# A change to a kernel

A Trainium2 kernel in raw Bass. Each change is traced through the code before it is run; then its result is given, and at the end why.

## The inputs

From the reference program:

~~~python
D_MODEL = 1024
BATCH = 1
SEQ = 512
DEPTH = 2
DEC_BATCH = 8
DEC_SEQ = 4
PAST_LEN = 2048
PAGE_SIZE = 128
N_EVEN = (DEPTH + 1) // 2
N_ODD = DEPTH // 2
HEAD_DIM = 64
A_HEADS = 8
A_KV_HEADS = 2
A_GROUP = A_HEADS // A_KV_HEADS
A_Q_W = A_HEADS * HEAD_DIM
A_KV_W = A_KV_HEADS * HEAD_DIM
WINDOW = 128
N_BUCKETS = 32
MAX_DISTANCE = 128
SG_GROUPS = 4
SG_GROUP_DIM = 128
SG_WIDTH = SG_GROUPS * SG_GROUP_DIM
CHUNK = 128
IN_EVEN = A_Q_W + 2 * A_KV_W + 2 * SG_WIDTH
MIX_EVEN = A_Q_W + SG_WIDTH
C_WIDTH = 512
CONV_WIDTH = 3
MLA_HEADS = 8
NOPE_DIM = 64
ROPE_DIM = 32
V_DIM = 64
Q_LORA = 768
KV_LORA = 256
ROPE_THETA = 10000.0
MLA_BLOCK = 128
IN_ODD = 3 * C_WIDTH + Q_LORA + KV_LORA + ROPE_DIM
MIX_ODD = C_WIDTH + MLA_HEADS * V_DIM
D_FF = 2816
EPS = 1e-6
NEG = -1e30
kernel_name = 'hybrid_swa_sgu_conv_mla_decoder_step'
~~~

The reference program's inputs, by name, type and shape:

~~~text
x_prompt: float32 [1, 512, 1024]
x_sample: float32 [8, 4, 1024]
cache_swa_k: float32 [1, 8, 128, 2, 64]
cache_swa_v: float32 [1, 8, 128, 2, 64]
state_conv: float32 [1, 8, 2, 512]
cache_mla_ckv: float32 [1, 160, 128, 256]
cache_mla_kpe: float32 [1, 160, 128, 32]
page_table: int32 [8, 16]
rel_bias: float32 [32, 8]
ffn1_norm: float32 [2, 1024]
ffn1_w_gate: float32 [2, 1024, 2816]
ffn1_w_up: float32 [2, 1024, 2816]
ffn1_w_down: float32 [2, 2816, 1024]
mix_norm: float32 [2, 1024]
ffn2_norm: float32 [2, 1024]
ffn2_w_gate: float32 [2, 1024, 2816]
ffn2_w_up: float32 [2, 1024, 2816]
ffn2_w_down: float32 [2, 2816, 1024]
even_w_in: float32 [1, 1024, 1792]
even_w_out: float32 [1, 1024, 1024]
attn_sinks: float32 [1, 8]
sgu_ln_g: float32 [1, 512]
sgu_ln_b: float32 [1, 512]
sgu_w: float32 [1, 4, 128, 128]
sgu_b: float32 [1, 4, 128]
odd_w_in: float32 [1, 1024, 2592]
odd_w_out: float32 [1, 1024, 1024]
conv_w: float32 [1, 3, 512]
mla_q_norm: float32 [1, 768]
mla_w_uq: float32 [1, 768, 768]
mla_kv_norm: float32 [1, 256]
mla_w_uk: float32 [1, 256, 8, 64]
mla_w_uv: float32 [1, 256, 8, 64]
final_norm: float32 [1024]
~~~

## The kernel

This version passes the check below. Parts that the changes do not touch are left out, as marked.

~~~python
from contextlib import ExitStack
import numpy as np
import concourse.bass as bass
from concourse import mybir
F32 = mybir.dt.float32
F32R = mybir.dt.float32r
I32 = mybir.dt.int32
ACT = mybir.ActivationFunctionType
ALU = mybir.AluOpType
AX = mybir.AxisListType.X
P = 128
D = 1024
SEQ = 512
DB, DS = 8, 4
NS = DB * DS
T = SEQ + NS
TH = T // 2
DT = D // P
# ... lines 19 to 25 left out
GROUP = 4
WIN = 128
# ... lines 28 to 51 left out
EVEN_IN = 14
K_TILE, V_TILE, Q_TILE, U_TILE = 4, 5, 6, 10
UNITS = ((1, 0), (2, 0), (0, None), (1, 1), (2, 1), ("sample", None), (3, 0), (3, 1))
SAMPLE = 5
FIRST_UNIT = 8
ODD_IN = 3 * CT + QT + KT + 1
# ... lines 58 to 72 left out
def decoder_step(nc, d):
    ctx = ExitStack()
    with ctx:
# ... lines 76 to 97 left out
        gate = place("gate", [P, T])
# ... lines 99 to 105 left out
        ident = place("ident", [P, P])
# ... lines 107 to 120 left out
        mix_hi = put("mix_hi", [P, DT, T], F32R)
        mix_lo = put("mix_lo", [P, DT, T], F32R)
# ... lines 123 to 125 left out
        v_cache = put("v_cache", [P, DB, P])
# ... lines 127 to 163 left out
        v_new = put("v_new", [DS, DB, P])
        prob_s = at("prob_s", [P, 2, WIN + DS], F32, rms.manual_sbuf_range[0])
        o_s = put("o_s", [P, 2, P])
        prob_st = put("prob_st", [P, 2, P])
        prob_st2 = put("prob_st2", [DS, 2, P])
# ... lines 169 to 225 left out
        for s, t in enumerate((mix_hi, mix_lo)):
# ... lines 227 to 241 left out
        ps = ctx.enter_context(nc.psum_tensor("ps", [P, 8, 512], F32))
# ... lines 243 to 289 left out
        mix_done = sem("mix_done")
# ... lines 291 to 307 left out
        swa_biased = sem("swa_biased")
# ... lines 309 to 311 left out
        swa_turned = sem("swa_turned")
        swa_copied = sem("swa_copied")
# ... lines 314 to 363 left out
        def unit_heads(k):
            n, pair = UNITS[k]
            if k == SAMPLE:
                return range(2)
            return range(HEADS) if n == 0 else range(GROUP * pair, GROUP * (pair + 1))
        def unit_view(k, t3d):
            return t3d[:].rearrange("p h (a k) -> p (h a) k", a=2) if UNITS[k][0] == 0 else t3d[:]
# ... lines 371 to 373 left out
        S_EVEN, S_ODD = START["even"], START["odd"]
        EVEN_OUT, ODD_UQ = S_EVEN + EVEN_IN, S_ODD + ODD_IN
        ODD_OUT = ODD_UQ + HEADS
        LAST_G, LAST_U = S_EVEN + SGT, S_EVEN + 2 * SGT
# ... lines 378 to 384 stand in the diff
        SWA_TILES, SGU_TILES = list(range(GROUP)), list(range(GROUP, DT))
        CONV_TILES, MLA_TILES = list(range(CT)), list(range(CT, DT))
        TURN_ORDER = [(j, i) for j in range(BLOCKS) for i in range(j, BLOCKS)]
# ... lines 388 to 457 left out
        def _(sp):
# ... lines 459 to 474 left out
            def load_matrix(start, w, first=0, end=None):
                for t in range(first, w.shape[0] if end is None else end):
# ... lines 477 to 483 left out
            sp.dma_start(d["o_kc"], d["k_nat"][:, DS:WIN]).then_inc(copied, 16)
            sp.dma_start(d["o_vc"], d["v_nat"][:, DS:WIN]).then_inc(copied, 16)
            load_matrix(EVEN_OUT, d["even_out"])
# ... lines 487 to 509 left out
        def _(pe):
            def panel(n, slot, rhs_hi, rhs_lo, tiles, wait_input=None, m=P, begin=True, end=True, token_halves=(0, 1), stop=None, first=False):
                if begin:
                    if not first:
                        pe.wait_ge(w_lo_done, n + 1)
                    if not (isinstance(n, int) and n < 2):
                        pe.wait_ge(acc_read, n - 1)
                for t in tiles:
                    if wait_input is not None:
                        wait_input(t)
                    hi, lo = w_hi[slot][:, t * m:(t + 1) * m], w_lo[slot][:, t * m:(t + 1) * m]
                    for w, r, one in ((hi, rhs_hi, 0), (hi, rhs_lo, 1), (lo, rhs_hi, 2)):
                        for a in token_halves:
                            last = pe.matmul(acc[slot][0:m, a, 0:TH], w, r[:, t, a * TH:(a + 1) * TH],
                                             start=(begin and t == tiles[0] and one == 0),
                                             stop=((end if stop is None else stop) and t == tiles[-1] and one == 2))
                if end:
                    last.then_inc(panel_done, 1)
# ... lines 528 to 539 left out
            def ffn(start, f, norm):
                for c in range(CHUNKS):
# ... lines 542 to 544 left out
                    if c == 0:
# ... lines 546 to 551 left out
                        panel(n0, n0 % 2, hx_hi, hx_lo, range(DT), split_input, first=(f == 0))
                        if f:
                            stats(sumsq_steps(norm))
                        panel(n0 + 1, (n0 + 1) % 2, hx_hi, hx_lo, range(DT))
# ... lines 556 to 559 left out
                    with pe.Fori(i0, FT) as i:
                        for s in range(2):
                            panel(n0 + 2 * i + s, (n0 + s) % 2, hx_hi, hx_lo, range(DT))
# ... lines 563 to 567 left out
                    panel(n1, n1 % 2, hid_hi, hid_lo, range(FT), hidden)
                    panel(n1 + 1, (n1 + 1) % 2, hid_hi, hid_lo, range(FT))
                    with pe.Fori(1, DT // 2) as i:
                        for s in range(2):
                            panel(n1 + 2 * i + s, (n1 + s) % 2, hid_hi, hid_lo, range(FT))
            def mixer_out_begin(start, tiles, pieces, which=(0, 1)):
                pe.wait_ge(mix_done, pieces)
                for t in which:
                    panel(start + t, (start + t) % 2, mix_hi, mix_lo, tiles, end=False)
            def mixer_out(start, early, late, pieces, token_halves=(0, 1)):
                pe.wait_ge(mix_done, pieces)
                for t in range(2):
                    panel(start + t, (start + t) % 2, mix_hi, mix_lo, late, begin=False, token_halves=token_halves)
                for t in range(2, DT):
                    panel(start + t, (start + t) % 2, mix_hi, mix_lo, early + late)
# ... lines 583 to 585 left out
            def turn_g(tt):
                rows = P if tt < BLOCKS else NS
                if tt == 0:
                    pe.wait_ge(gelu_done, SGT)
                    pe.wait_ge(rms_done, stat(1))
                if tt == 2:
                    pe.wait_ge(shift_done, 2)
                if tt >= 4:
                    pe.wait_ge(v_ln_read, tt - 3)
                for g in range(SGT):
                    last = pe.transpose(ps[0:rows, 4 + tt % 4, g * P:(g + 1) * P], pre[:, g, tt * P:tt * P + rows], ident[:])
                last.then_inc(g_turned, 1)
            def gate_matmul(g):
                b0 = 2 * (g % 2)
                if g == 0:
                    pe.wait_ge(acc_read, EVEN_OUT - 1)
                    pe.wait_ge(v_ln_done, 5)
                if g == 1:
                    pe.wait_ge(v_tok_done, 2)
                if g >= 2:
                    pe.wait_ge(mix_ready, g - 1)
                for c in range(BLOCKS):
                    pe.matmul(ps[:, b0, c * P:(c + 1) * P], v_ln[:, c, g * P:(g + 1) * P], sgu_w[:, g, :], start=True, stop=True)
                pe.matmul(ps[:, b0 + 1, 0:NS], v_ln[0:NS, 4, g * P:(g + 1) * P], sgu_ws[:, g, :], start=True, stop=True)\
                  .then_inc(gate_sum, 1)
# ... lines 611 to 620 left out
            def turn_v():
                pe.wait_ge(acc_read, S_EVEN + V_TILE + 1)
                pe.wait_ge(v_ln_read, 3)
                for n in range(BLOCKS):
                    last = pe.transpose(ps[:, 6, n * P:(n + 1) * P], pre[:, V_TILE, n * P:(n + 1) * P], ident[:])
                last.then_inc(v_turned, 1)
            def turn_v_new():
                pe.wait_ge(acc_read, EVEN_OUT)
                for b in range(DB):
                    last = pe.transpose(ps[0:DS, 2 + b // 4, (b % 4) * P:(b % 4 + 1) * P],
                                        pre[:, V_TILE, SEQ + b * DS:SEQ + (b + 1) * DS], ident[:])
                last.then_inc(v_turned, 1)
            def unit_score(k):
                n = UNITS[k][0]
                if k + FIRST_UNIT < EVEN_IN:
                    pe.wait_ge(acc_read, S_EVEN + FIRST_UNIT + k)
                if k == 0:
                    pe.wait_ge(v_ln_read, 5)
# ... lines 639 to 645 stand in the diff
                    for b in range(DB):
                        r = NS * (b % 4)
                        pe.matmul(ps[r:r + NS, 4 + b // 4, 0:WIN], q_bd[:, b, :], k_cache[:, b, :], start=True, stop=True)
                        last = pe.matmul(ps[r:r + NS, 4 + b // 4, WIN:WIN + DS], q_bd[:, b, :],
                                         pre[:, K_TILE, SEQ + b * DS:SEQ + (b + 1) * DS], start=True, stop=True)
                else:
                    keys_from = max(n - 1, 0) * WIN
                    wide = (n + 1) * WIN - keys_from
                    for i in range(len(unit_heads(k))):
                        if n == 0:
                            r, tile = HD * (i // GROUP), Q_TILE + i % GROUP
                        else:
                            r, tile = HD * (i // 2), Q_TILE + 2 * UNITS[k][1] + i % 2
                        at0 = 4 * 512 + i * wide
                        last = pe.matmul(ps_flat[:, at0:at0 + wide], pre[r:r + HD, tile, n * WIN:(n + 1) * WIN],
                                         pre[r:r + HD, K_TILE, keys_from:(n + 1) * WIN], start=True, stop=True)
                last.then_inc(swa_scored, 1)
# ... lines 663 to 669 stand in the diff
                for part in range(2):
                    if k == SAMPLE:
                        for g in range(2):
# ... lines 673 to 679 stand in the diff
                            src = p[:, part * GROUP + i, :] if n == 0 else p[:, i, part * WIN:(part + 1) * WIN]
                            last = pe.transpose(ps[:, 6 - part, i * WIN:(i + 1) * WIN], src, ident[:])
                    last.then_inc(swa_turned, 1)
            def unit_values(k):
                n, pair = UNITS[k]
                pe.wait_ge(swa_copied, 2 * (k + 1))
# ... lines 686 to 696 stand in the diff
                                         prob_t_of(k)[:, kv, :, :], start=True, stop=True)
                else:
                    for part in range(2):
                        for kv in range(2):
                            last = pe.matmul(ps[kv * HD:(kv + 1) * HD, 7, pair * 2 * WIN:(pair + 1) * 2 * WIN],
                                             v_tok[:, n - 1 + part, kv * HD:(kv + 1) * HD],
                                             prob_t_of(k)[:, part, 2 * kv:2 * kv + 2, :], start=(part == 0), stop=(part == 1))
                last.then_inc(swa_out, 1)
            def turn_sample():
                pe.wait_ge(o_s_copied, 1)
                for g in range(2):
                    last = pe.transpose(ps[:, 7, (2 + g) * P:(3 + g) * P], o_s[:, g, :], ident[:])
# ... lines 709 to 717 stand in the diff
                for t in range(EVEN_IN):
                    n = S_EVEN + t
                    k = t - FIRST_UNIT
                    if k < 0:
# ... lines 722 to 730 stand in the diff
                    if t == 0:
                        stats(sumsq_steps(1))
                        pe.wait_ge(even_landed, EVEN_LOADS)
                    if t == 1:
# ... lines 735 to 739 left out
                        turn_g(2)
                        turn_g(3)
                    if t == SGT + 2:
                        turn_g(4)
# ... lines 744 to 766 stand in the diff
                for c in range(KT):
                    last = pe.matmul(ps[:, 4 + p % 2, :], w_uk[:, c, p * P:(p + 1) * P], ckv[:, c, 0:SEQ],
                                     start=(c == 0), stop=(c == KT - 1))
                last.then_inc(kf_ready, 1)
# ... lines 771 to 779 left out
            def mla_score(h, first=0, end=BLOCKS):
# ... lines 781 to 784 left out
                for k in range(first, end):
# ... lines 786 to 790 left out
            def mla_turn(h, k):
# ... lines 792 to 797 left out
                for n, (j, i) in enumerate(TURN_ORDER[4 * k:4 * k + 4]):
                    last = pe.transpose(ps[:, 3, n * P:(n + 1) * P], p_mla[:, i * (i + 1) // 2 + j, :], ident[:])
                last.then_inc(mla_turned, 1)
            def mla_values(h):
                if h == 0:
                    pe.wait_ge(vm_done, BLOCKS)
                if h >= 2:
                    pe.wait_ge(mix_done, MLA_PIECE + h - 1)
# ... lines 806 to 818 left out
            def absorb_turn():
                pe.wait_ge(absorb_copied, 2)
                for g in range(2):
                    for j in range(2):
                        pe.transpose(ps[0:QK, 3, (2 * j + g) * P:(2 * j + g + 1) * P], qt[:, g, j * QK:(j + 1) * QK], ident[:])
                    pe.transpose(ps[0:NOPE, 6, g * P:(g + 1) * P], qt[:, g, 2 * QK:KV_LORA], ident[:])
                    for c in range(KT):
                        last = pe.transpose(ps[:, 7, (2 * c + g) * P:(2 * c + g + 1) * P], qt[:, g, c * P:(c + 1) * P], ident[:])
                last.then_inc(qa_ready, 1)
            def turn_new():
                pe.wait_ge(qa_done, 1)
                for c in range(KT):
                    last = pe.transpose(ps[0:NS, 6, c * P:(c + 1) * P], ckv[:, c, SEQ:T], ident[:])
# ... lines 832 to 840 left out
            def turn_new_probs():
                pe.wait_ge(new_exp, GROUPS)
                for g in range(GROUPS):
                    last = pe.transpose(ps[0:NS, 7, g * P:(g + 1) * P], p_n[:, g, :], ident[:])
# ... lines 845 to 867 left out
            def turn_row(r):
# ... lines 869 to 875 left out
                for k in range(4):
                    last = pe.transpose(ps[:, 6, k * P:(k + 1) * P], p_s[:, k * PAGE:(k + 1) * PAGE], ident[:])
# ... lines 878 to 888 left out
            def turn_latents(g):
                pe.wait_ge(o_tok_done, g + 1)
                pe.wait_ge(s_copied, min(ROWS * (g + 1) + 1, ALL_ROWS))
                for c in range(KT):
                    last = pe.transpose(ps[:, 6, c * P:(c + 1) * P], o_acc[g][:, c * P:(c + 1) * P], ident[:])
                last.then_inc(o_turned, 1)
            def out_begin(t):
                n = ODD_OUT + t
                pe.wait_ge(mix_done, MLA_PIECE + HEADS)
                panel(n, n % 2, mix_hi, mix_lo, CONV_TILES, end=False)
                panel(n, n % 2, mix_hi, mix_lo, MLA_TILES, begin=False, end=False, token_halves=(0,), stop=True)
# ... lines 900 to 932 left out
            def odd():
                def split_input(t):
                    pe.wait_ge(hx_done, 4 * DT + t + 1)
                for t in range(ODD_IN):
                    n = S_ODD + t
                    panel(n, n % 2, hx_hi, hx_lo, range(DT), split_input if t == 0 else None)
# ... lines 939 to 943 left out
                for h in range(HEADS):
# ... lines 945 to 947 left out
                    panel(n, n % 2, cq_hi, cq_lo, range(QT), split_cq if h == 0 else None)
# ... lines 949 to 973 left out
                mixer_out(ODD_OUT, CONV_TILES, MLA_TILES, EVEN_PIECES + ODD_PIECES, token_halves=(1,))
# ... lines 975 to 982 left out
        def _(act):
            def split_hi(n, slot, cols):
# ... lines 985 to 987 left out
                act.activation(w_hi[slot][:, 0:cols], raw[slot][:, 0:cols], ACT.Copy).then_inc(w_hi_done, 1)
# ... lines 989 to 997 left out
            def input_hi(norm, m):
                act.activation(tile_of(hx_hi, m), tile_of(x, m), ACT.Copy, scale=gains[:, norm, bass.ds(m, 1)])\
                   .then_inc(hx_hi_done, 1)
            def first_tile():
# ... lines 1002 to 1006 left out
                act.activation(halves(gate[:]), acc_of(0), ACT.Copy).then_inc(acc_read, 1)
# ... lines 1008 to 1012 left out
                act.activation(halves(up[:]), acc_of(1), ACT.Copy).then_inc(acc_read, 1)
                act.wait_ge(first_scaled, 1)
                act.activation(silu[:], gate[:], ACT.Silu).then_inc(silu_done, 1)
                act.wait_ge(prod_ready, 1)
                act.activation(hid_hi[:, 0, :], prod[:], ACT.Copy).then_inc(hid_hi_done, 1)
            def ffn(start, f, norm):
                for c in range(CHUNKS):
                    n0 = start + c * (2 * FT + DT)
                    h0 = (f * CHUNKS + c) * FT
                    def tile(i, cols):
                        split_hi(n0 + 2 * i + 2, n0 % 2, cols)
                        act.wait_ge(acc_read, n0 + 2 * i + 1)
                        act.activation(silu[:], gate[:], ACT.Silu).then_inc(silu_done, 1)
                        split_hi(n0 + 2 * i + 3, (n0 + 1) % 2, cols)
                        act.wait_ge(prod_ready, h0 + i + 1)
                        act.activation(tile_of(hid_hi, i), prod[:], ACT.Copy).then_inc(hid_hi_done, 1)
# ... lines 1029 to 1049 left out
            def mixer_out(start, norm):
                for m in range(DT):
                    split_next(start + m)
                    act.wait_ge(acc_read, start + m + 1)
                    input_hi(norm + 1, m)
            def mix_upper(out, src, ready, count):
                act.wait_ge(ready, count)
                act.activation(out, src, ACT.Copy).then_inc(mix_hi_done, 1)
            def unit_exps(k):
                c0 = unit_cols(k).start
                act.wait_ge(swa_max, k + 1)
                if k == SAMPLE:
                    rows = [prob_s[:, g, :] for g in range(2)]
                else:
                    rows = [unit_view(k, prob[k % 2])[:, i, :] for i in range(len(unit_heads(k)))]
                for i, p in enumerate(rows):
                    act.activation(p, p, ACT.Exp, bias=nmax[:, c0 + i:c0 + i + 1], accum_out=rsum[:, c0 + i:c0 + i + 1])
                act.activation(esink[:, c0:c0 + len(rows)], dsink[:, c0:c0 + len(rows)], ACT.Exp).then_inc(swa_exp, 1)
            def unit_copies(k):
# ... lines 1069 to 1081 stand in the diff
                    act.wait_ge(o_s_turned, 1)
                    for kv in range(2):
                        r = kv * HD
                        last = act.activation(mix_hi[r:r + HD, 0:GROUP, SEQ:T].rearrange("p h (b t) -> p b h t", b=DB),
                                              ps[r:r + HD, 7, 2 * P:4 * P].rearrange("p (b g h t) -> p b g h t", b=DB, g=2, h=GROUP)[:, :, kv],
                                              ACT.Copy)
                    last.then_inc(mix_hi_done, 1)
                else:
                    tiles = slice(0, GROUP) if n == 0 else slice(2 * pair, 2 * pair + 2)
                    mix_upper(mix_hi[:, tiles, n * WIN:(n + 1) * WIN],
                              ps[:, 7, tiles.start * WIN:tiles.stop * WIN].rearrange("p (h q) -> p h q", q=WIN), swa_out, k + 1)
            def copy_sample():
                act.wait_ge(swa_out, SAMPLE + 1)
                act.activation(o_s[:].rearrange("p g c -> p (g c)"), ps[:, 7, 0:2 * P], ACT.Copy).then_inc(o_s_copied, 1)
# ... lines 1096 to 1098 left out
            def gate_upper(g):
                mix_upper(mix_hi[:, GROUP + g, :], (up if g % 2 else prod)[:], mix_ready, g + 1)
            def even():
                for t in range(EVEN_IN):
# ... lines 1103 to 1112 left out
                    if t == 1:
                        act.wait_ge(shift_ready, 1)
                        act.activation(shift[:].rearrange("p g t -> p (g t)"), ps[:, 6, :], ACT.Copy).then_inc(shift_done, 1)
                        act.activation(shift_s[:].rearrange("p g t -> p (g t)"), ps[:, 7, 0:SGT * NS], ACT.Copy).then_inc(shift_done, 1)
                    if t == SGT + 3:
                        act.wait_ge(v_turned, 1)
                        act.activation(v_tok[:].rearrange("p n c -> p (n c)"), ps[:, 6, :], ACT.Copy).then_inc(v_tok_done, 1)
                    k = t - FIRST_UNIT + 1
                    if k >= 2:
                        unit_copies(k - 2)
# ... lines 1123 to 1127 left out
                    if 2 <= k < EVEN_IN - FIRST_UNIT:
                        unit_upper(k - 2)
                    if 0 <= k < EVEN_IN - FIRST_UNIT:
                        unit_exps(k)
# ... lines 1132 to 1150 stand in the diff
                    n = S_ODD + t
                    if t == 0:
                        root(stat(4), D)
                    if n == CKV0 + 1:
                        root(stat(4) + 1, Q_LORA)
                    split_next(n)
                    if t < 3 * CT and t % 3 == 2:
                        mix_upper(mix_hi[:, t // 3, :], prod[:], mix_ready, SGT + t // 3 + 1)
                    if CQ0 <= n < CKV0:
                        c = n - CQ0
                        act.wait_ge(acc_read, n + 1)
                        act.activation(cq_hi[:, c, :], (prod if c % 2 else silu)[:], ACT.Copy, scale=q_gain[:, c:c + 1]).then_inc(cq_hi_done, 1)
                for h in range(HEADS):
# ... lines 1164 to 1166 left out
                    if h == 1:
                        act.wait_ge(kpe_done, 1)
                        for hh in range(HEADS):
                            last = act.activation(kf[NOPE:QK, hh, :], kpe[NOPE:QK, 0:SEQ], ACT.Copy)
                        last.then_inc(kf_done, 1)
                for h in range(HEADS):
                    act.wait_ge(kf_ready, h // 2 + 1)
                    r = NOPE * (h % 2)
                    act.activation(kf[0:NOPE, h, :], ps[r:r + NOPE, 4 + h // 2 % 2, :], ACT.Copy).then_inc(kf_done, 1)
                def values_of(j):
                    act.wait_ge(vm_ready, j + 1)
                    act.activation(v_mla[:, j, :], ps[:, j % 3, :], ACT.Copy).then_inc(vm_done, 1)
# ... lines 1179 to 1184 left out
                def row_copy(r):
# ... lines 1186 to 1191 left out
                    act.activation(p_st[:].rearrange("p j r -> p (j r)"), ps[:, 6, :], ACT.Copy).then_inc(s_copied, 1)
# ... lines 1193 to 1205 left out
                act.activation(ckv_new[:], ps[0:NS, 6, 0:KV_LORA], ACT.Copy).then_inc(new_copied, 1)
# ... lines 1207 to 1214 left out
                act.activation(p_st2[:].rearrange("p g r -> p (g r)"), ps[0:NS, 7, 0:GROUPS * P], ACT.Copy).then_inc(new_copied, 1)
# ... lines 1216 to 1218 left out
                for h in range(HEADS):
# ... lines 1220 to 1222 left out
                    for c in range(3):
                        act.wait_ge(mla_turned, 3 * h + c + 1)
                        n = min(4, len(TURN_ORDER) - 4 * c)
                        act.activation(p_mla_t[:, 4 * c:4 * c + n, :].rearrange("p s q -> p (s q)"), ps[:, 3, 0:n * P], ACT.Copy)\
# ... lines 1227 to 1232 left out
                    mix_upper(mix_hi[r:r + VD, CT + h // 2, 0:SEQ], ps[r:r + VD, 4, :], mla_out, h + 1)
# ... lines 1234 to 1238 left out
                mix_upper(mix_hi[:, CT:2 * CT, SEQ:T], ps[:, 4, 0:CT * NS].rearrange("p (h t) -> p h t", h=CT), s_out, 1)
                mixer_out(ODD_OUT, 4)
# ... lines 1241 to 1245 left out
            act.activation(w_hi[0][:, 0:FIRST], raw[0][:, 0:FIRST], ACT.Copy).then_inc(first_hi, 1)
            act.wait_ge(gains_landed, 16)
            for t in range(DT):
                wait_x(act, t)
                input_hi(0, t)
                if t == 1:
                    act.wait_ge(raw_landed[0], 16)
                    act.activation(w_hi[0][:, FIRST:DT * P], raw[0][:, FIRST:DT * P], ACT.Copy).then_inc(w_hi_done, 1)
# ... lines 1254 to 1262 left out
        def _(dve):
# ... lines 1264 to 1291 left out
            def mix_lower(piece, out, src, hi):
                dve.wait_ge(mix_hi_done, piece + 1)
                dve.tensor_tensor(out, src, hi.bitcast(F32), ALU.subtract).then_inc(mix_done, 1)
            def first_tile():
# ... lines 1296 to 1312 left out
                dve.tensor_tensor(gate[:], gate[:], rinv[:], ALU.mult).then_inc(first_scaled, 1)
# ... lines 1314 to 1318 left out
            def ffn(start, f, norm):
                for c in range(CHUNKS):
                    n0 = start + c * (2 * FT + DT)
                    h0 = (f * CHUNKS + c) * FT
                    def tile(i, cols):
                        dve.wait_ge(panel_done, n0 + 2 * i + 1)
                        dve.tensor_tensor(halves(gate[:]), acc_of(n0 % 2), halves(rinv[:]), ALU.mult).then_inc(acc_read, 1)
# ... lines 1326 to 1359 left out
            def mixer_out(start, norm):
                for m in range(DT):
                    add_to_x(start + m, (start + m) % 2, m, 1.0)
                    split_next(start + m)
                    input_lo(norm + 1, m)
            def turned_g(tt):
                rows = P if tt < BLOCKS else NS
                dve.wait_ge(g_turned, tt + 1)
                dve.tensor_copy(v_ln[0:rows, tt, :], ps[0:rows, 4 + tt % 4, :]).then_inc(v_ln_read, 1)
                dve.wait_ge(v_ln_read, tt + 1)
                link(dve.bn_stats(ln_st[0:rows, :], v_ln[0:rows, tt, :]))
                stats_of = dve.bn_aggr(ln_mv[0:rows, tt, :], ln_st[0:rows, :])
                if tt == BLOCKS:
# ... lines 1373 to 1375 left out
            def normed_g(tt):
                rows = P if tt < BLOCKS else NS
                v = v_ln[0:rows, tt, :]
                dve.tensor_scalar(v, v, ln_mv[0:rows, tt, 0:1], ln_r[0:rows, tt:tt + 1], ALU.subtract, ALU.mult).then_inc(v_ln_done, 1)
            def gated(g):
# ... lines 1381 to 1383 left out
                if g >= 2:
                    dve.wait_ge(mix_done, even_piece("gate", g - 2) + 1)
# ... lines 1386 to 1394 left out
            def gated_lower(g):
                mix_lower(even_piece("gate", g), mix_lo[:, GROUP + g, :], (up if g % 2 else prod)[:], mix_hi[:, GROUP + g, :])
            def unit_in(k):
                n, pair = UNITS[k]
                if k >= 2:
                    dve.wait_ge(swa_turned, 2 * (k - 1))
                dve.wait_ge(swa_scored, k + 1)
                if k == SAMPLE:
                    cols = unit_cols(k, 2)
                    for g in range(2):
                        last = dve.scalar_tensor_tensor(out=prob_s[:, g, :], in0=ps[:, 4 + g, 0:WIN + DS], scalar=SWA_SCALE, in1=bias_s[:],
                                                        op0=ALU.mult, op1=ALU.add)
                    last.then_inc(swa_biased, 1)
                    dve.wait_ge(swa_biased, k + 1)
                    link(dve.tensor_reduce(smax[:, cols], prob_s[:], AX, ALU.max))
                    link(dve.tensor_scalar(smax[:, cols], smax[:, cols], sink_s[:, 0:1], None, ALU.max))
                    link(dve.tensor_scalar(nmax[:, cols], smax[:, cols], -1.0, None, ALU.mult))
                    dve.tensor_scalar(dsink[:, cols], nmax[:, cols], sink_s[:, 0:1], None, ALU.add).then_inc(swa_max, 1)
                else:
                    cols = unit_cols(k)
                    p = unit_view(k, prob[k % 2])
                    scores = ps_flat[:, 4 * 512:6 * 512].rearrange("p (h k) -> p h k", h=len(unit_heads(k)))
                    if n == 0:
                        sinks = sink[:, HEADS:2 * HEADS]
                        for two in range(HEADS // 2):
                            to = slice(GROUP * (two % 2) + 2 * (two // 2), GROUP * (two % 2) + 2 * (two // 2) + 2)
                            last = dve.scalar_tensor_tensor(out=p[:, to, :], in0=scores[:, to, :], scalar=SWA_SCALE,
                                                            in1=bias[:, 2 * two:2 * two + 2, WIN:2 * WIN], op0=ALU.mult, op1=ALU.add)
                    else:
                        heads = slice(unit_heads(k).start, unit_heads(k).stop)
                        sinks = sink[:, heads]
                        last = dve.scalar_tensor_tensor(out=p, in0=scores, scalar=SWA_SCALE, in1=bias[:, heads, :], op0=ALU.mult, op1=ALU.add)
                    last.then_inc(swa_biased, 1)
                    dve.wait_ge(swa_biased, k + 1)
                    link(dve.tensor_reduce(smax[:, cols], p, AX, ALU.max))
                    link(dve.tensor_tensor(smax[:, cols], smax[:, cols], sinks, ALU.max))
                    dve.tensor_scalar(nmax[:, cols], smax[:, cols], -1.0, None, ALU.mult)
                    dve.tensor_tensor(dsink[:, cols], sinks, smax[:, cols], ALU.subtract).then_inc(swa_max, 1)
            def unit_out(k):
                c0 = unit_cols(k).start
                if k == SAMPLE:
                    rows = [prob_s[:, g, :] for g in range(2)]
                else:
                    rows = [unit_view(k, prob[k % 2])[:, i, :] for i in range(len(unit_heads(k)))]
                cols = unit_cols(k, len(rows))
                dve.wait_ge(swa_exp, k + 1)
                link(dve.tensor_tensor(rsum[:, cols], rsum[:, cols], esink[:, cols], ALU.add))
                link(dve.reciprocal(rden[:, cols], rsum[:, cols]))
                for i, p in enumerate(rows):
                    last = dve.tensor_scalar(p, p, rden[:, c0 + i:c0 + i + 1], None, ALU.mult)
                last.then_inc(swa_prob, 1)
            def unit_lower(k):
                n, pair = UNITS[k]
                if k == SAMPLE:
                    dve.wait_ge(mix_hi_done, even_piece("unit", k) + 1)
                    for kv in range(2):
                        r = kv * HD
                        last = dve.tensor_tensor(mix_lo[r:r + HD, 0:GROUP, SEQ:T].rearrange("p h (b t) -> p b h t", b=DB),
                                                 ps[r:r + HD, 7, 2 * P:4 * P].rearrange("p (b g h t) -> p b g h t", b=DB, g=2, h=GROUP)[:, :, kv],
                                                 mix_hi[r:r + HD, 0:GROUP, SEQ:T].bitcast(F32).rearrange("p h (b t) -> p b h t", b=DB), ALU.subtract)
                    last.then_inc(mix_done, 1)
                else:
                    tiles = slice(0, GROUP) if n == 0 else slice(2 * pair, 2 * pair + 2)
                    mix_lower(even_piece("unit", k), mix_lo[:, tiles, n * WIN:(n + 1) * WIN],
                              ps[:, 7, tiles.start * WIN:tiles.stop * WIN].rearrange("p (h q) -> p h q", q=WIN),
                              mix_hi[:, tiles, n * WIN:(n + 1) * WIN])
            def even():
                for t in range(EVEN_IN):
# ... lines 1463 to 1468 left out
                    if 1 <= k < EVEN_IN - FIRST_UNIT:
                        unit_out(k - 1)
# ... lines 1471 to 1479 left out
                    if t == SGT + 2:
                        turned_g(4)
                    if t == SGT + 3:
# ... lines 1483 to 1492 stand in the diff
                        for kv in range(2):
                            r = kv * HD
                            last = dve.tensor_copy(
                                q_bd[r:r + HD, :, kv * GROUP * DS:(kv + 1) * GROUP * DS].rearrange("p b (h t) -> p b h t", h=GROUP),
# ... lines 1497 to 1518 stand in the diff
                out = prod[:, 0:SEQ]
                out_s = prod[:, SEQ:T].rearrange("p (b s) -> p b s", b=DB)
                link(dve.tensor_scalar(out, conv_z[:, t, 0:SEQ], conv_w[:, 0, t:t + 1], None, ALU.mult))
                link(dve.tensor_scalar(out_s, zs[:, :, 0:DS], conv_w[:, 0, t:t + 1], None, ALU.mult))
                for j in range(1, 3):
                    link(dve.scalar_tensor_tensor(out=out, in0=conv_z[:, t, j:j + SEQ], scalar=conv_w[:, j, t:t + 1], in1=out,
                                                  op0=ALU.mult, op1=ALU.add))
                    link(dve.scalar_tensor_tensor(out=out_s, in0=zs[:, :, j:j + DS], scalar=conv_w[:, j, t:t + 1], in1=out_s,
# ... lines 1527 to 1565 left out
            def mla_lower(h):
                r = VD * (h % 2)
                mix_lower(MLA_PIECE + h, mix_lo[r:r + VD, CT + h // 2, 0:SEQ], ps[r:r + VD, 4, :], mix_hi[r:r + VD, CT + h // 2, 0:SEQ])
# ... lines 1569 to 1606 left out
            def odd():
                for t in range(ODD_IN):
# ... lines 1609 to 1615 left out
                    if t < 3 * CT:
                        scaled(n, (gate, up, silu)[t % 3][:], rinv[:])
                        split_next(n)
                        dve.wait_ge(acc_read, n + 1)
                        if t % 3 == 1:
                            link(dve.tensor_tensor(conv_z[:, t // 3, 2:SEQ + 2], gate[:, 0:SEQ], up[:, 0:SEQ], ALU.mult))
                            link(dve.tensor_tensor(conv_zs[:, t // 3, :, 2:DS + 2], gate[:, SEQ:T].rearrange("p (b s) -> p b s", b=DB),
                                                   up[:, SEQ:T].rearrange("p (b s) -> p b s", b=DB), ALU.mult))
                        if t % 3 == 2:
                            convolve(t // 3)
                            mix_lower(CONV_PIECE + t // 3, mix_lo[:, t // 3, :], prod[:], mix_hi[:, t // 3, :])
# ... lines 1627 to 1637 left out
                    else:
                        if n == KPE:
                            invert(stat(4) + 1, gate)
# ... lines 1641 to 1647 left out
                for h in range(HEADS):
                    n = ODD_UQ + h
                    if h == 0:
                        link(dve.tensor_tensor(sin[QK:P, :], sin[QK:P, :], gate[QK:P, :], ALU.mult))
                        link(dve.tensor_tensor(gate[NOPE:QK, :], gate[NOPE:QK, :], cos[NOPE:QK, :], ALU.mult))
# ... lines 1653 to 1657 left out
                    dve.tensor_tensor(halves(qf[0:QK, h, :]), acc_of(n % 2, QK), halves(gate[0:QK, :]), ALU.mult)
# ... lines 1659 to 1735 left out
        def _(pool):
# ... lines 1737 to 1805 left out
            pool.wait_ge(acc_read, EVEN_OUT)
# ... lines 1807 to 1812 left out
            pool.wait_ge(mix_done, EVEN_PIECES)
# ... lines 1814 to 1973 left out
~~~

## The check

Each version is built for the chip and then run in the instruction-level simulator with its race detector on. The run must end, and the outputs must be finite and agree with the reference within bounds. A version can fail by a data race, a semaphore race, a deadlock, NaN or inf, wrong values, a read of memory that it has not written, or a refusal by the build. The simulator fills memory that was never written with NaN and refuses most reads of bytes that still belong to an earlier tile.

## Change 1, to the kernel above

~~~diff
--- before.py
+++ after.py
@@ -378,7 +378,7 @@
         CQ0, CKV0, KPE = S_ODD + 3 * CT, S_ODD + 3 * CT + QT, S_ODD + 3 * CT + QT + KT
         EVEN_PIECES = len(UNITS) + SGT
         ODD_PIECES = CT + HEADS + 1
-        EVEN_ORDER = ("unit0", "unit1", "unit2", "unit3", "unit4", "gate0", "gate1", "unit5", "gate2", "gate3", "unit6", "unit7")
+        EVEN_ORDER = ("unit0", "unit1", "unit2", "unit3", "unit4", "gate0", "unit5", "gate1", "unit6", "gate2", "unit7", "gate3")
         def even_piece(kind, i):
             return EVEN_ORDER.index(f"{kind}{i}")
         CONV_PIECE, MLA_PIECE, MLA_S_PIECE = EVEN_PIECES, EVEN_PIECES + CT, EVEN_PIECES + CT + HEADS
@@ -639,7 +639,7 @@
                 else:
                     pe.wait_ge(swa_biased, k)
                 if k >= 2:
-                    pe.wait_ge(swa_copied, 2 * (k - 1))
+                    pe.wait_ge(swa_copied, 2 * (k - 2 if k - 2 == SAMPLE else k - 1))
                 if k == SAMPLE:
                     pe.wait_ge(q_bd_ready, 1)
                     pe.wait_ge(cache_landed, 32)
@@ -663,7 +663,8 @@
             def unit_turn(k):
                 n = UNITS[k][0]
                 pe.wait_ge(swa_prob, k + 1)
-                pe.wait_ge(swa_biased, min(k + 2, len(UNITS)))
+                if k != SAMPLE:
+                    pe.wait_ge(swa_biased, min(k + 2, len(UNITS)))
                 pe.wait_ge(swa_copied, 2 * k)
                 if k == 0:
                     pe.wait_ge(v_tok_done, 1)
@@ -673,7 +674,7 @@
                             if part == 0:
                                 last = pe.transpose(ps[:, 6, g * P:(g + 1) * P], prob_s[:, g, 0:WIN], ident[:])
                             else:
-                                last = pe.transpose(ps[0:DS, 5, g * P:(g + 1) * P], prob_s[:, g, WIN:WIN + DS], ident[:])
+                                last = pe.transpose(ps[0:DS, 6, (2 + g) * P:(3 + g) * P], prob_s[:, g, WIN:WIN + DS], ident[:])
                     else:
                         p = unit_view(k, prob[k % 2])
                         for i in range(GROUP):
@@ -686,11 +687,15 @@
                 if k:
                     pe.wait_ge(mix_done, even_piece("unit", k - 1) + 1)
                 if k == SAMPLE:
-                    for b in range(DB):
-                        g, r = b // 4, NS * (b % 4)
-                        out = ps[r:r + NS, 7, g * P:(g + 1) * P]
-                        pe.matmul(out, prob_st[:, g, r:r + NS], v_cache[:, b, :], start=True, stop=False)
-                        last = pe.matmul(out, prob_st2[:, g, r:r + NS], v_new[:, b, :], start=False, stop=True)
+                    for g in range(2):
+                        for cached in (True, False):
+                            for b in range(4 * g, 4 * g + 4):
+                                r = NS * (b % 4)
+                                out = ps[r:r + NS, 7, g * P:(g + 1) * P]
+                                if cached:
+                                    pe.matmul(out, prob_st[:, g, r:r + NS], v_cache[:, b, :], start=True, stop=False)
+                                else:
+                                    last = pe.matmul(out, prob_st2[:, g, r:r + NS], v_new[:, b, :], start=False, stop=True)
                 elif n == 0:
                     for kv in range(2):
                         last = pe.matmul(ps[kv * HD:(kv + 1) * HD, 7, :], v_tok[:, 0, kv * HD:(kv + 1) * HD],
@@ -709,9 +714,15 @@
                 last.then_inc(o_s_turned, 1)
             def even_out_begin(t):
                 n = EVEN_OUT + t
-                pe.wait_ge(mix_done, even_piece("gate", 3) + 1)
-                panel(n, n % 2, mix_hi, mix_lo, SGU_TILES, end=False)
-                panel(n, n % 2, mix_hi, mix_lo, SWA_TILES, begin=False, end=False, token_halves=(0,), stop=True)
+                pe.wait_ge(mix_done, even_piece("gate", 2) + 1)
+                panel(n, n % 2, mix_hi, mix_lo, SGU_TILES[:3], end=False)
+                panel(n, n % 2, mix_hi, mix_lo, SWA_TILES, begin=False, end=False, token_halves=(0,))
+            def even_out_end(t):
+                n = EVEN_OUT + t
+                pe.wait_ge(mix_done, EVEN_PIECES)
+                for a in range(2):
+                    panel(n, n % 2, mix_hi, mix_lo, SGU_TILES[3:], begin=False, end=False, token_halves=(a,), stop=(a == 0))
+                panel(n, n % 2, mix_hi, mix_lo, SWA_TILES, begin=False, token_halves=(1,))
             def even():
                 def split_input(t):
                     pe.wait_ge(hx_done, DT + t + 1)
@@ -722,9 +733,9 @@
                         panel(n, n % 2, hx_hi, hx_lo, range(DT), split_input if t == 0 else None)
                     else:
                         panel(n, n % 2, hx_hi, hx_lo, range(DT // 2), end=False)
+                        unit_score(k)
                         if k >= 2:
                             unit_values(k - 2)
-                        unit_score(k)
                         panel(n, n % 2, hx_hi, hx_lo, range(DT // 2, DT), begin=False)
                         if k >= 1:
                             unit_turn(k - 1)
@@ -744,23 +755,26 @@
                     if t == SGT + 3:
                         turn_v()
                 gate_matmul(0)
+                unit_score(6)
+                unit_values(4)
                 turn_v_new()
-                unit_values(4)
-                unit_score(6)
-                gate_matmul(1)
                 unit_turn(SAMPLE)
                 unit_score(7)
+                gate_matmul(1)
                 unit_values(SAMPLE)
-                gate_matmul(2)
                 unit_turn(6)
                 turn_sample()
+                gate_matmul(2)
+                unit_turn(7)
+                unit_values(6)
                 gate_matmul(3)
-                unit_turn(7)
+                unit_values(7)
                 even_out_begin(0)
-                unit_values(6)
                 even_out_begin(1)
-                unit_values(7)
-                mixer_out(EVEN_OUT, SGU_TILES, SWA_TILES, EVEN_PIECES, token_halves=(1,))
+                for t in range(2):
+                    even_out_end(t)
+                for t in range(2, DT):
+                    panel(EVEN_OUT + t, (EVEN_OUT + t) % 2, mix_hi, mix_lo, SGU_TILES + SWA_TILES)
             def nope_keys(p):
                 if p >= 2:
                     pe.wait_ge(kf_done, 2 * p - 1)
@@ -1069,13 +1083,13 @@
                 if k >= 2:
                     act.wait_ge(swa_out, k - 1)
                 for part in range(2):
-                    act.wait_ge(swa_turned, 2 * k + part + 1)
+                    act.wait_ge(swa_turned, 2 * k + (2 if k == SAMPLE else part + 1))
                     if k != SAMPLE:
                         act.activation(prob_t_of(k)[:, part, :, :].rearrange("p h q -> p (h q)"), ps[:, 6 - part, :], ACT.Copy).then_inc(swa_copied, 1)
                     elif part == 0:
                         act.activation(prob_st[:].rearrange("p g r -> p (g r)"), ps[:, 6, 0:2 * P], ACT.Copy).then_inc(swa_copied, 1)
                     else:
-                        act.activation(prob_st2[:].rearrange("p g r -> p (g r)"), ps[0:DS, 5, 0:2 * P], ACT.Copy).then_inc(swa_copied, 1)
+                        act.activation(prob_st2[:].rearrange("p g r -> p (g r)"), ps[0:DS, 6, 2 * P:4 * P], ACT.Copy).then_inc(swa_copied, 1)
             def unit_upper(k):
                 n, pair = UNITS[k]
                 if k == SAMPLE:
@@ -1132,19 +1146,19 @@
                 act.wait_ge(v_turned, 2)
                 act.activation(v_new[:].rearrange("p (a b) c -> p a (b c)", a=2), ps[0:DS, 2:4, :], ACT.Copy).then_inc(v_tok_done, 1)
                 unit_upper(4)
-                gate_upper(0)
                 unit_copies(SAMPLE)
                 unit_exps(6)
+                unit_exps(7)
+                copy_sample()
+                unit_copies(6)
+                gate_upper(0)
+                unit_upper(SAMPLE)
+                unit_copies(7)
                 gate_upper(1)
-                copy_sample()
-                unit_exps(7)
-                unit_upper(SAMPLE)
+                unit_upper(6)
                 gate_upper(2)
-                unit_copies(6)
+                unit_upper(7)
                 gate_upper(3)
-                unit_copies(7)
-                unit_upper(6)
-                unit_upper(7)
                 mixer_out(EVEN_OUT, 1)
             def odd():
                 for t in range(ODD_IN):
@@ -1483,10 +1497,14 @@
                         dve.wait_ge(ln_sd_done, 1)
                         link(dve.reciprocal(ln_r[:, 0:4], ln_sd[:, 0:4]))
                         link(dve.reciprocal(ln_r[0:NS, 4:5], ln_sd[0:NS, 4:5]))
-                        for tt in range(5):
-                            normed_g(tt)
                     if 0 <= k < EVEN_IN - FIRST_UNIT:
                         unit_in(k)
+                    if k == 0:
+                        normed_g(0)
+                        normed_g(1)
+                    if k == 1:
+                        for tt in range(2, 5):
+                            normed_g(tt)
                     if 2 <= k < EVEN_IN - FIRST_UNIT:
                         unit_lower(k - 2)
                     if t == Q_TILE + GROUP:
@@ -1497,22 +1515,22 @@
                                 pre[r:r + HD, Q_TILE:Q_TILE + GROUP, SEQ:T].rearrange("p h (b t) -> p b h t", b=DB))
                         last.then_inc(q_bd_ready, 1)
                 unit_out(SAMPLE)
+                unit_in(6)
+                unit_lower(4)
+                unit_in(7)
+                unit_out(6)
                 gated(0)
-                unit_in(6)
+                unit_out(7)
                 gated(1)
-                unit_lower(4)
                 gated_lower(0)
-                unit_out(6)
-                unit_in(7)
+                unit_lower(SAMPLE)
                 gated(2)
                 gated_lower(1)
-                unit_lower(SAMPLE)
-                unit_out(7)
+                unit_lower(6)
                 gated(3)
                 gated_lower(2)
+                unit_lower(7)
                 gated_lower(3)
-                unit_lower(6)
-                unit_lower(7)
                 mixer_out(EVEN_OUT, 1)
             def convolve(t):
                 zs = conv_zs[:, t]
~~~

### Trace

1. Hunks in order:
- `EVEN_ORDER` permuted: unit5, gate1, unit6, gate2, unit7, gate3 now at 6 to 11.
- `unit_score`: `swa_copied` target for k=7 drops from 12 to 10.
- `unit_turn`: SAMPLE skips the `swa_biased` wait. Its 4-row transposes move from bank 5 to bank 6, columns 256:512.
- `unit_values(SAMPLE)`: cached and new matmuls regrouped in bank 7.
- `even_out_begin` waits for gate 2 and takes SGU tiles 4 to 6; `even_out_end` is new.
- PE loop: score ahead of values. PE tail reordered.
- ACT: SAMPLE copies both wait for 12, and the second reads bank 6. Tail reordered.
- DVE: `normed_g` delayed, tail reordered.

2. Do the piece indices match the increments? ACT uppers in the tail run unit4, gate0, unit5, gate1, unit6, gate2, unit7, gate3, after units 0 to 3 in the loop. DVE lowers run in the same sequence. Both equal the new `EVEN_ORDER`, so each `mix_hi_done` and `mix_done` count names the right piece, and each counter here has one incrementing engine.

3. Bank 5 with the smaller wait. `unit_score(7)` writes banks 4 and 5. Their last users are the unit 6 scores, read by `unit_in(6)` and covered by `swa_biased` 7, and the part 1 turn of unit 4, copied at count 10. SAMPLE's turn no longer uses bank 5, so 10 suffices. `unit_turn(6)` returns to bank 5 only after `swa_biased` 8.

4. Bank 6 with both SAMPLE parts. PE waits for `swa_copied` 10, so unit 4 has left bank 6. ACT waits for `swa_turned` 2·5+2=12 before either copy, so it never reads while PE writes part 1. `unit_turn(6)` waits for 12 copies. Columns (2+g)·128 end at 512, and the source `ps[0:DS, 6, 2 * P:4 * P]` has 256 columns, matching `prob_st2` [4,2,128]. These transposes do not accumulate, so sharing the bank harms no sum.

5. SAMPLE accumulation. For g=0 the cached matmuls start at partitions 0, 32, 64, 96, then the new ones add in the same four quadrants. The Trainium skill's PSUM page says `first_mm` clears the bank only on the written quadrants, so the four open groups are independent. The g=1 starts clear bits of g=0 columns in the same quadrants, but those groups have ended. `v_new` is ready: `gate_matmul(1)` waited for `v_tok_done` 2 earlier on PE.

6. Loop order. At k=2, `unit_score(2)` needs `swa_biased` 2 and `swa_copied` 2. At k=5 it needs 5 and 8; `unit_copies(3)` behind that needs `swa_out` 2, given by `unit_values(1)` at k=3. No score needs the values now placed after it. `unit_values(3)` then needs 8 copies and `mix_done` 3, from DVE's `unit_lower(2)`.

7. Tail deadlock search.
- Score 6: biased 6, copied 10, from the loop.
- Values 4: mix_done 4. `turn_v_new`: acc_read.
- Turn 5: `swa_prob` 6 from `unit_out(5)`.
- Score 7: biased 7, from `unit_in(6)`, needing turned 10 and scored 7.
- Gate 1: v_tok_done 2 from ACT.
- Values 5: copied 12. ACT first passes `unit_upper(4)` on swa_out 5, already given. mix_done 5 comes from `unit_lower(4)`.
- Turn 6: biased 8 and prob 7. `unit_in(7)` needs turned 12 and scored 8, both earlier on PE.
- `turn_sample`: `copy_sample` follows both exps, which need swa_max 8, and itself needs swa_out 6; all available.
- Gate 2: mix_ready 1. `gated(0)` comes after `unit_out(6)`, which needs swa_exp 7.

8. Continued.
- Turn 7: prob 8 and copied 14, from `unit_copies(6)` after turned 14.
- Values 6: mix_done 7. DVE has `gated(1)`, `gated_lower(0)` and `unit_lower(SAMPLE)`; ACT has `gate_upper(0)` and the SAMPLE upper after `o_s_turned`. All precede.
- Gate 3: mix_ready 2.
- Values 7: copied 16; mix_done 9 needs `gated(2)` on gate_sum 3, gate 1 lower, and unit 6 upper on swa_out 7. Given.
- Begin 0: mix_done 10 needs `gated(3)` on gate_sum 4 and mix_done 8. Given.
- Ends: mix_done 12 needs unit 7 on swa_out 8, then gate 3.
No cycle appears.

9. Bank 7. Values 5 writes in unit 4's bank after mix_done 5, which follows both ACT and DVE reads. `turn_sample` waits for `o_s_copied`. Values 6 waits for unit 5's lower (7), and values 7 for unit 6's lower (9). There is no two-engine overlap.

10. Banks 0 to 3 under the earlier begin. `even_out_begin(1)` writes banks 2 and 3, read by `gated(3)`. Does mix_done 10 cover that? DVE issues `gated(3)` before `gated_lower(2)`, and the queue is strict FIFO. Issue order alone would not say completion, but the VectorE page says the next op does not start until the pipe empties, with an exception for un-held ops. `gated_lower(2)` additionally waits on `mix_hi_done` 10, which is gate 2's and not gate 3's. Unless the left-out body of `gated` waits for it, the final read of `gated(3)` rests on in-order completion at DVE. The same form orders `nmax`, written without an increment before the `swa_max` increment. Lines 1386 to 1394 are left out, but an increment by a later DVE instruction comes after the earlier one's end in that model.

11. Data in the early panels. Tiles 4 to 6 are gates 0 to 2, complete at 10. SWA half 0 covers tokens 0:272; units 0 to 4 cover 0:384 in all four tiles, pieces 0 to 4. Concurrent writes touch tile 7 or columns from 384 up. Start falls on tile 4 for each half-bank. Half 0 stops on tile 7, and half 1 stops on the last SWA tile with `panel_done`. All eight tiles are added once in each half: 3+4+1, and 3+1+4.

12. Softmax buffers. `unit_in(7)` now precedes `unit_out(6)`. `prob[1]` against `prob[0]` is disjoint. Could statistics columns collide? `unit_cols` is left out; it takes k, and a set by k or by parity separates 6 from 7. `prob_t_of` is also hidden; `unit_copies(6)` waits for swa_out 5 and `unit_copies(7)` for 6, freeing the buffers of units 4 and 5.

13. `normed_g` delay. All five still run in the loop, at k=0 and k=1, with `ln_r` linked before. `gate_matmul(0)` waits for `v_ln_done` 5. `gated(2)` and `gated(3)` reuse `prod` and `up` after lowers 0 and 1, waits 6 and 8.

14. Weighing: counts, banks and orders close in the printed lines. The riskiest new access is `even_out_begin(1)` into banks 2 and 3, closed by `pe.wait_ge(mix_done, even_piece("gate", 2) + 1)` with `gated(3)` ahead of `gated_lower(2)`. What remains is the hidden `unit_cols` and the body of `gated`. The forecast is a pass.

Verdict before the run: it passes the check (chance of passing: 86 in 100).

### Result

The version passed the check. It also gave the right result on a Trainium2 chip.

## Why change 1 passed

A near version failed with a data race:

~~~text
PsumBankConflict: PSUM bank conflict (core 0): Activation READ(ps) and the earlier PE WRITE(ps) both use PSUM bank 6, partitions 0-31, and nothing orders them: the earlier instruction is PE instruction #4004 and engine Activation is only synchronized with PE instructions through #4002.
Prior Instruction I-4527 :  PE Matmult out=[dt.float32@ps_set+3456:[[4096, 4], [1, 128]]] in=[dt.float32@ident_68_set:[[128, 128], [1, 128]], dt.float32@prob_s_112_set+260:[[264, 128], [1, 4]]] start_tensor_calc=True stop_tensor_calc=True is_transpose=True tile_size=(128, 32) tile_position=(0, 0)  update:S[swa_turned]++1
[cut]
~~~

From that version to this one:

~~~diff
--- before.py
+++ after.py
@@ -715,7 +715,13 @@
             def even_out_begin(t):
                 n = EVEN_OUT + t
-                pe.wait_ge(mix_done, even_piece("gate", 3) + 1)
-                panel(n, n % 2, mix_hi, mix_lo, SGU_TILES, end=False)
-                panel(n, n % 2, mix_hi, mix_lo, SWA_TILES, begin=False, end=False, token_halves=(0,), stop=True)
+                pe.wait_ge(mix_done, even_piece("gate", 2) + 1)
+                panel(n, n % 2, mix_hi, mix_lo, SGU_TILES[:3], end=False)
+                panel(n, n % 2, mix_hi, mix_lo, SWA_TILES, begin=False, end=False, token_halves=(0,))
+            def even_out_end(t):
+                n = EVEN_OUT + t
+                pe.wait_ge(mix_done, EVEN_PIECES)
+                for a in range(2):
+                    panel(n, n % 2, mix_hi, mix_lo, SGU_TILES[3:], begin=False, end=False, token_halves=(a,), stop=(a == 0))
+                panel(n, n % 2, mix_hi, mix_lo, SWA_TILES, begin=False, token_halves=(1,))
             def even():
                 def split_input(t):
@@ -766,5 +772,8 @@
                 even_out_begin(0)
                 even_out_begin(1)
-                mixer_out(EVEN_OUT, SGU_TILES, SWA_TILES, EVEN_PIECES, token_halves=(1,))
+                for t in range(2):
+                    even_out_end(t)
+                for t in range(2, DT):
+                    panel(EVEN_OUT + t, (EVEN_OUT + t) % 2, mix_hi, mix_lo, SGU_TILES + SWA_TILES)
             def nope_keys(p):
                 if p >= 2:
@@ -1075,5 +1084,5 @@
                     act.wait_ge(swa_out, k - 1)
                 for part in range(2):
-                    act.wait_ge(swa_turned, 2 * k + part + 1)
+                    act.wait_ge(swa_turned, 2 * k + (2 if k == SAMPLE else part + 1))
                     if k != SAMPLE:
                         act.activation(prob_t_of(k)[:, part, :, :].rearrange("p h q -> p (h q)"), ps[:, 6 - part, :], ACT.Copy).then_inc(swa_copied, 1)
~~~

Change 1 moves the second part of the sample unit's turn from bank 5 to bank 6, `ps[0:DS, 6, (2 + g) * P:(3 + g) * P]`, beside the first part. Before it, ACT could copy part 0 from bank 6 at `swa_turned` 11 while PE wrote part 1 in bank 5. Now both parts share bank 6 on partitions 0-31, so disjoint columns do not help. The PSUM page of the Trainium skill gives the rule: two engines may not use one bank and quadrant at once. For `SAMPLE`, `act.wait_ge(swa_turned, 2 * k + (2 if k == SAMPLE else part + 1))` gives 12 for both copies, after the last part 1 transpose.

The near version waited for `2 * k + part + 1`, which is 11 for part 0. Its message names PE #4004, with ACT ordered only through #4002. The printed write at ps+3456 is bank 6 (3072) plus 384, with four rows: the part 1 transpose for g = 1. The ACT instruction is cut off, but it is likely the part 0 copy to `prob_st`. In the other direction, PE's `pe.wait_ge(swa_copied, 2 * k)` keeps `unit_turn(6)` out of bank 6 until both copies are done.

The trace in hindsight. The forecast was right. Step 4 decided it: it derives 12 for both copies and says ACT never reads while PE writes part 1, which is the near version's fault. Step 10 rests on in-order completion at DVE and on the left-out body of `gated`. Step 12 guesses at `unit_cols` and `prob_t_of`. The simulator's pass settles these doubts for its own rules, and the separate correct chip result shows only that the output was right there. Step 14 names `even_out_begin(1)` as the riskiest access, while the near run points to bank 6; that early start was not run in a broken form.

To carry over. When a PE write is moved into a PSUM bank that another engine reads, recount that reader's semaphore target so that it covers the last PE write to the same bank and quadrant that PE does not itself hold back until the read is done, even where the columns are disjoint.
